# A change to a kernel

A Trainium2 kernel in raw Bass. Each change is traced through the code before it is run; then its result is given, and at the end why.

## The inputs

From the reference program:

~~~python
D_MODEL = 1024
BATCH = 1
SEQ = 256
DEPTH = 2
MEM_LEN = 256
MLA_HEADS = 8
MLA_NOPE = 64
MLA_ROPE = 32
MLA_V = 64
Q_LORA = 384
KV_LORA = 256
ROPE_THETA = 10000.0
Q_BLOCK = 128
HG_HEADS = 4
HG_KDIM = 128
HG_VDIM = 128
HG_CHUNK = 64
MEM_HEADS = 4
MEM_HDIM = 128
D_FF = 2816
N_BRANCH = 3
NORM_EPS = 1e-6
MLA_QK = MLA_NOPE + MLA_ROPE
HG_K = HG_HEADS * HG_KDIM
HG_V = HG_HEADS * HG_VDIM
MEM_W = MEM_HEADS * MEM_HDIM
IN_SPLITS = (Q_LORA, KV_LORA, MLA_ROPE, HG_K, HG_K, HG_V, HG_V, MEM_W, N_BRANCH * D_MODEL)
D_IN = sum(IN_SPLITS)
PLE_DIM = 256
NEG_INF = -1e30
NUM_BUCKETS = 32
MAX_DISTANCE = 128
A_HEADS = 4
A_HEAD_DIM = 64
A_QBLOCK = 128
B_HEADS = 8
B_GROUPS = 2
B_REP = B_HEADS // B_GROUPS
B_HEAD_DIM = 64
B_CMP_LEN = 32
B_CMP_STRIDE = 16
B_CMP_HIDDEN = 256
B_SEL_BLOCK = 64
B_SEL_TOPK = 16
B_WINDOW = 512
B_QBLOCK = 64
B_SEL_FORCE = 1e6
C_HEADS = 8
C_GROUPS = 2
C_REP = C_HEADS // C_GROUPS
C_HEAD_DIM = 64
C_WINDOW = 128
C_QBLOCK = 128
def setup_inputs(seed=0):
    out = dict(first_inputs(seed))
    for name, value in second_inputs(seed + 1).items():
        if name != "x":
            out[name + "_2"] = value
    return out
def setup_inputs(seed=0):
    import zlib
    import numpy as np
    out = dict(_drawn_inputs(seed))
    spreads = {}
    factors = {'ffn1_norm': 4.054,
     'mix_norm': 3.247,
     'q_lat_norm': 8.0,
     'kv_lat_norm': 8.0,
     'hg_out_norm': 6.089,
     'mem_norm': 8.0,
     'ffn2_norm': 4.488,
     'diff_subln_2': 2.749,
     'nsa_cmp_pos_2': 2.927,
     'swa_sinks_2': 8.0}
    for name, (base, spread) in spreads.items():
        noise = np.random.default_rng([zlib.crc32(name.encode()), seed]).standard_normal(out[name].shape)
        drawn = base * np.exp(spread * noise) if base else spread * noise
        out[name] = jnp.asarray(drawn.astype(out[name].dtype))
    for name, factor in factors.items():
        out[name] = (out[name] * factor).astype(out[name].dtype)
    return out
~~~

## The kernel

This version passes the check below. Parts that the changes do not touch are left out, as marked.

~~~python
import numpy as np
import concourse.bass as bass
from concourse import mybir
from concourse.alu_op_type import AluOpType as ALU
from contextlib import ExitStack
REGION_WORDS = 26420
TAIL = 24880
FP = mybir.dt.float32
FR = mybir.dt.float32r
I32 = mybir.dt.int32
ACT = mybir.ActivationFunctionType
AX = mybir.AxisListType
P = 128
T = 256
NT = T // P
D = 1024
DK = D // P
FF = 2816
FK = FF // P
DEPTH = 2
EPS = 1e-6
NEG = -1e30
MLA_H, NOPE, ROPE = 8, 64, 32
QK = NOPE + ROPE
Q_LORA, KV_LORA = 384, 256
HG_H, CHUNK = 4, 64
MEM_H = 4
LEVELS = 8
A_H = 4
N_CMP, CMP_STRIDE, CMP_LEN = 15, 16, 32
BUCKETS, BIAS_H = 32, 20
LAM_INIT = [0.8 - 0.6 * float(np.exp(-0.3 * l)) for l in range(DEPTH)]
TURN = (6.28125, 0.001934051513671875, 2.0 * float(np.pi) - 6.28125 - 0.001934051513671875)
BANKS = 8
BIAS_WRITES, BIAS_READS = 8, 4
# ... lines 36 to 42 stand in the diff
C_Q, C_KV, C_KR, C_HQ, C_HF, C_HI, C_HG, C_MQ, C_GATE = 0, 384, 640, 672, 1184, 1696, 2208, 2720, 3232
(D_AQ, D_AK, D_AV, D_BQ, D_BKC, D_BVC, D_BKS, D_BVS, D_BKW, D_BVW, D_BG, D_CQ, D_CK, D_CV,
 D_GATE) = (0, 512, 1024, 1536, 2048, 2176, 2304, 2432, 2560, 2688, 2816, 2840, 3352, 3480, 3608)
def blocks(qt):
    return min(N_CMP, ((qt + 1) * P - CMP_LEN) // CMP_STRIDE + 1)
class Tally:
    def __init__(self):
        self.n = {}
    def add(self, name, k=1):
        before = self.n.get(name, 0)
        self.n[name] = before + k
        return before
def constants():
    parts, at, n = [], {}, 0
    def put(name, a):
        nonlocal n
        full = np.zeros((P, a.shape[1]), np.float32)
        full[:a.shape[0]] = a
        parts.append(full)
        at[name] = n
        n += a.shape[1]
    put("ident", np.eye(P, dtype=np.float32))
    put("ones", np.ones((P, P), np.float32))
    s, t = np.arange(P)[:, None], np.arange(P)[None, :]
    put("pair0", (s == t).astype(np.float32))
    for l in range(LEVELS - 1):
        put(f"pair{l + 1}", ((s >> (l + 1) == t >> (l + 1)) & (s >> l & 1 == 0) & (t >> l & 1 == 1)).astype(np.float32))
    j = np.arange(2 * P)[None, :]
    put("causal", np.where(s - j + P >= 0, 0.0, NEG).astype(np.float32))
    swap = np.zeros((P, ROPE), np.float32)
    for i in range(ROPE // 2):
        swap[64 + ROPE // 2 + i, i] = -1.0
        swap[64 + i, ROPE // 2 + i] = 1.0
    put("swap", swap)
    freq = np.zeros((P, 1), np.float32)
    inv = (np.float32(10000.0) ** (-np.arange(0, ROPE, 2, dtype=np.float32) / np.float32(ROPE))).astype(np.float32)
    freq[64:96, 0] = np.concatenate([inv, inv])
    put("freq", freq)
    i = np.arange(2 * T)
    d = 255 - i
    m = np.maximum(d, 0)
    half = BUCKETS // 2
    large = half + (np.log(np.maximum(m, 1).astype(np.float32) / np.float32(half)) / np.float32(np.log(P / half))
                    * np.float32(BUCKETS - half)).astype(np.int32)
    bucket = np.where(m < half, m, np.minimum(large, BUCKETS - 1))
    hot = np.zeros((BUCKETS + 2, 2 * T), np.float32)
    hot[bucket, i] = 1.0
    hot[BUCKETS] = np.where(d < 0, NEG, 0.0)
    hot[BUCKETS + 1] = np.where((d >= P), NEG, 0.0)
    put("hot", hot)
    rows = np.zeros((2, BIAS_H), np.float32)
    rows[0] = 1.0
    rows[1, 12:] = 1.0
    mask_rows = np.zeros((P, BIAS_H), np.float32)
    mask_rows[BUCKETS:BUCKETS + 2] = rows
    put("mask_rows", mask_rows)
    put("eps", np.full((P, 1), EPS, np.float32))
    put("sees", (np.arange(P) >= CMP_LEN - 1).astype(np.float32)[:, None])
    return np.concatenate(parts, axis=1), at
def constant_places():
    return constants()[1]
VECS = {}
def pack_vectors(v):
    parts, n = [], 0
    def put(name, a):
        nonlocal n
        a = np.asarray(a, np.float32)
        full = np.zeros((P, a.shape[1]), np.float32)
        full[:a.shape[0]] = a
        parts.append(full)
        VECS[name] = n
        n += a.shape[1]
    def cols(a):
        return np.asarray(a).reshape(-1, P).T
    for l in range(DEPTH):
        for name in ("ffn1_norm", "mix_norm", "q_lat_norm", "kv_lat_norm", "hg_out_norm", "mem_norm", "ffn2_norm"):
            put(f"{name}{l}", cols(v[name][l]))
        for k in range(4):
            put(f"norm_g{l}{k}", cols(v["norm_g_2"][l, k]))
        put(f"subln{l}", cols(v["diff_subln_2"][l]))
# ... lines 123 to 131 left out
class Plan:
    def __init__(self):
# ... lines 134 to 138 left out
        self.place = []
        self.before = []
        self.after = []
# ... lines 142 to 147 left out
        self.words = []
# ... lines 149 to 162 left out
    def slab(self, last, dmas=1, split=False, words=SLOT, places=BASE, pooled=False):
        s = len(self.slab_last)
        place = min(places, key=self.free_at)
        before = self.latest[place]
        self.latest[place] = s
        self.place.append(place)
        self.before.append(before)
        self.after.append(self.idle_from[place])
# ... lines 171 to 173 left out
        self.words.append(words)
# ... lines 175 to 180 left out
    def slabs(self, name, per_slab, dmas=1, split=False, words=SLOT, places=BASE):
# ... lines 182 to 184 left out
        for n in per_slab:
            self.total += n
            self.slab(self.total - 1 if n else self.total, dmas, split, words, places)
# ... lines 188 to 239 left out
def make_plan():
    pl = Plan()
    def ffn(name, places, mixed=False):
# ... lines 243 to 245 left out
        for q in range(DK // 2):
            for t, kt in enumerate(PARTS):
# ... lines 248 to 250 left out
                pl.slabs(name + ".out", [2 if t == len(PARTS) - 1 else 0], split=True, words=kt * 256, places=over)
# ... lines 252 to 259 left out
    for l in range(DEPTH):
# ... lines 261 to 263 left out
        for i, (c, width, n) in enumerate(WIN1):
            pl.slabs(L + f"win{i}", [n], split=c != C_KR, words=DK * width, places=MIX if i > 2 else BASE)
# ... lines 266 to 269 left out
            if i >= PAIRS_AFTER:
                pl.products(L + f"pairs{i - PAIRS_AFTER}", 2)
        if l == 0:
            pl.products("bias", 1)
        pl.slabs(L + "uq", [4, 4], places=MIX)
        pl.products(L + f"pairs{LEVELS}", 1)
        pl.slabs(L + "uk", [8], places=MIX)
        pl.slabs(L + "uv", [2], places=MIX)
        pl.products(L + "swap", 5)
        pl.products(L + "hg.o", 2)
        pl.slabs(L + "hg.gate0", [2] * 2, split=True)
        pl.products(L + "hg.norm", 2)
        pl.slabs(L + "hg.gate1", [2] * 2, split=True)
        pl.slabs(L + "hg.out", [4, 4])
        attention(L + "mla", "mla")
        pl.products(L + "mem.norm", 1)
        pl.idle(3)
        pl.slabs(L + "mla.out", [4, 4], split=True, places=SIDE)
        pl.slabs(L + "mem.kv", [2] * 4, split=True, places=SIDE)
        pl.idle(5)
        attention(L + "mem", "mem", ENDS)
        pl.idle(4)
        pl.slabs(L + "mem.out", [4, 4], split=True, places=ENDS)
        pl.slabs(L + "wout", [2] * 2, places=FEED_1)
        pl.slabs(L + "wout", [2] * 2, split=True, places=FEED_1)
        ffn(L + "ffn2", FEED_1)
    for l in range(DEPTH):
        L = f"2.{l}."
        ffn(L + "ffn1", FEED_2, mixed=True)
        pl.idle(6, 7)
        for i, (kind, _, width, n) in enumerate(WIN2):
            places = MIX if i > 2 else BASE
            pl.slabs(L + f"win{i}", [n], dmas={"pairs": 4, "keys": 2, "values": 2}.get(kind, 1),
                     split=kind not in ("gate", "kv"), words=DK * width, places=places)
            if kind == "shift":
                pl.twice.append(len(pl.slab_last) - 1)
            if i == 0:
                pl.products(L + "mix.norm", 1)
            if i in CMP_AFTER:
                pl.slabs(L + f"cmp{CMP_AFTER[i]}", [1], places=MIX)
            if i in TURN_AFTER:
                pl.products(L + f"turn{TURN_AFTER.index(i)}", 1)
            if i == CMP2_AFTER:
                pl.slabs(L + "cmp.out", [2], dmas=2, places=MIX)
        attention(L + "A", "A")
        pl.products(L + "C.early0", 1)
        pl.products(L + "A.norm", 2)
        pl.slab_first[L + "C.early"] = len(pl.slab_last)
        pl.products(L + "C.early1", EARLY - 1)
        for m in range(0, EARLY - 1, 2):
            pl.slab(pl.first[L + "C.early1"] + m, split=True, pooled=True)
        pl.slabs(L + "A.out", [4, 4], split=True)
        attention(L + "B", "B")
        pl.idle(3)
        pl.slabs(L + "B.out", [4, 4], dmas=2, places=SIDE)
        attention(L + "C", "C", SIDE)
        pl.idle(4)
        pl.slabs(L + "C.out", [4, 4], dmas=2, places=SIDE)
        pl.slabs(L + "wout", [2] * 2, places=FEED_2)
        pl.slabs(L + "wout", [2] * 2, split=True, places=FEED_2)
        ffn(L + "ffn2", FEED_2)
        pl.slabs(L + "ple.p", [8], places=FEED_2)
        pl.products(L + "ple.norm", 1)
        pl.slabs(L + "ple.gate", [2] * 4, split=True, places=FEED_2)
    pl.products("2.final.norm", 1)
    return pl
def build(nc, w, vec_places, out, scratch_rows):
    pl = make_plan()
    first, slab_first = pl.first, pl.slab_first
    cst = constant_places()
    n_cst, n_vec = w["cst"].shape[1], w["vec"].shape[1]
    block1 = [f"1.{l}." for l in range(DEPTH)]
    block2 = [f"2.{l}." for l in range(DEPTH)]
    ctx = ExitStack()
    with ctx:
        def sb(name, shape, dt=FP):
            return ctx.enter_context(nc.sbuf_tensor(name, shape, dt))
        def sem(name):
            return ctx.enter_context(nc.semaphore(name))
        cst_sb = sb("cst_sb", [P, n_cst])
# ... lines 350 to 356 stand in the diff
            raw.append(sb(f"RAW{i}", [P, SLOT]))
            low.append(nc.alloc_sbuf_tensor_at(f"WL{i}", [P, SLOT], FR, offset=at))
            high.append(sb(f"WH{i}", [P, SLOT], FR))
        V = sb("V", [P, T])
        RSTD = sb("RSTD", [P, T])
        COS = sb("COS", [P, T])
        SIN = sb("SIN", [P, T])
        SILU = sb("SILU", [P, 2, T])
        TMP = sb("TMP", [P, 2, 512])
        LB = sb("LB", [P, 6, HG_H])
        LAM = sb("LAM", [P, 6, DEPTH])
        TAB = sb("TAB", [P, BIAS_H])
        RCOL = sb("RCOL", [P, NT])
# ... lines 370 to 375 stand in the diff
        def region(*shape):
            n = int(np.prod(shape))
            a = REGION[:, used[0]:used[0] + n]
            used[0] += n
            assert used[0] <= REGION_WORDS, used[0]
            if len(shape) == 2:
                return a.rearrange("p (a b) -> p a b", b=shape[1])
            if len(shape) == 3:
                return a.rearrange("p (a b c) -> p a b c", b=shape[1], c=shape[2])
            if len(shape) == 4:
                return a.rearrange("p (a b c d) -> p a b c d", b=shape[1], c=shape[2], d=shape[3])
            return a
        def overlay(name, shape, at, dt=FR):
            return nc.alloc_sbuf_tensor_at(name, shape, dt, offset=region_base + 4 * at)
        for i, at in OVERLAYS.items():
            raw.append(overlay(f"RAW{i}", [P, SLOT], at, FP))
# ... lines 392 to 400 stand in the diff
        ACC_2, SQX_2 = U[:, DK - 3, :], U[:, DK - 4, :]
        used[0] = 0
        GATE = region(DK, T)
        MRG = region(DK, T)
        OT = region(4, T)
        PT = region(3, 2, 512)
        S = region(3, 2, 2, 260)
        both = used[0]
        used[0] = both - 3 * 2 * 2 * 260 - 2 * 2 * 512
        MK, MV = region(4, T), region(NT, 512)
        used[0] = both - 2 * 2 * 2 * 260
        Z, HK = region(HG_H * T), region(HG_H * T)
        used[0] = both
        CQ, CKV = region(3, T), region(2, T)
        QH, KH = region(MLA_H, T), region(MLA_H, T)
        latent_at = used[0]
        VM = region(NT, 512)
        MQ = region(4, T)
        LAT = TMP[:, 1, T:2 * T]
        LATENT_SQ = REGION[:, latent_at:latent_at + 5 * T].rearrange("p (k t) -> p k t", t=T)
        memory_at = used[0]
        HQ, HGT, VH = region(HG_H, T), region(HG_H, T), region(NT, 512)
        MEM_SQ = REGION[:, memory_at:memory_at + DK * T].rearrange("p (k t) -> p k t", t=T)
        GS = region(HG_H * T)
        HG_SQ = GS.rearrange("p (k t) -> p k t", t=T)
        HX = region(2, HG_H * T)
        MEM = HX.rearrange("p a (b t) -> p (a b) t", t=T)
        assert used[0] == TAIL
        AT = region(HG_H, 3, P)
        RESET = REGION[:, used[0] - HG_H * 3 * P:used[0] - HG_H * 3 * P + HG_H * T]
# ... lines 431 to 437 stand in the diff
        BVS, BVW = BV[:, :, 0:P], BV[:, :, P:2 * P]
        BG = region(NT, 24)
        BLK = region(16, 30)
        GY, HID, HID2 = region(2, 30), region(2, 30), region(2, 30)
        BLK2 = region(16, 30)
        KCMP, VCMP = region(16), region(2, 64)
        WIN = region(BIAS_H, T)
        CS = region(3, 2, 16)
        PLE = MRG
        PIN = region(2, T)
        ps = ctx.enter_context(nc.psum_tensor("ps", [P, BANKS, 512], FP))
        ROWS = sb("ROWS", [P, 512])
        product_done = sem("product_done")
        evicted = [sem(f"evicted{b}") for b in range(BANKS)]
        weights_in = [sem(f"weights_in{i}") for i in range(PLACES)]
        inputs_in = sem("inputs_in")
        constants_read = sem("constants_read")
        gains_in = sem("gains_in")
        x_in = [sem(f"x_in{i}") for i in range(2)]
        x_squared = sem("x_squared")
        mem_in = sem("mem_in")
        mem_step = sem("mem_step")
        mem_high = sem("mem_high")
        mem_low = sem("mem_low")
        layer_in = sem("layer_in")
        windows_in = sem("windows_in")
        scratch_out = sem("scratch_out")
        result_out = sem("result_out")
        setup_done = sem("setup_done")
        angle_ready = sem("angle_ready")
        rope_ready = sem("rope_ready")
        squares_ready = sem("squares_ready")
        sum_ready = sem("sum_ready")
        weights_high = sem("weights_high")
        weights_low = sem("weights_low")
        weights_low_pool = sem("weights_low_pool")
        early_opened = sem("early_opened")
        u_full = sem("u_full")
        u_high = sem("u_high")
        u_low = sem("u_low")
        hidden_high = sem("hidden_high")
        hidden_low = sem("hidden_low")
        hidden_full = sem("hidden_full")
        gate_done = sem("gate_done")
        ple_added = sem("ple_added")
        ple_opened = sem("ple_opened")
        part_read = sem("part_read")
        mean_ready = sem("mean_ready")
        rstd_ready = sem("rstd_ready")
        normed = sem("normed")
        hidden_ready = sem("hidden_ready")
        max_ready = sem("max_ready")
        exp_done = sem("exp_done")
        probs_ready = sem("probs_ready")
        merged_ready = sem("merged_ready")
        merged_high = sem("merged_high")
        merged_low = sem("merged_low")
        roped = sem("roped")
        hg_vec = sem("hg_vec")
        hg_act = sem("hg_act")
        pair_ready = sem("pair_ready")
        keys_ready = sem("keys_ready")
        hg_opened = sem("hg_opened")
        hg_scaled = sem("hg_scaled")
        pairs_summed = sem("pairs_summed")
        result_ready = sem("result_ready")
        blocks_ready = sem("blocks_ready")
        opened = sem("opened")
        gelu_vec = sem("gelu_vec")
        gelu_act = sem("gelu_act")
        vec_step = sem("vec_step")
        act_step = sem("act_step")
        block = ctx.enter_context(nc.Block())
        def sums(kind, i, b, keys):
            if kind == "B":
                return CS[:, i % 3, :, keys] if b == 0 else S[:, i % 3, b - 1, :, keys]
            return S[:, i % 3, 0, :, keys]
        def early_gate(m):
            return SILU[:, m, :] if m < 2 else PIN[:, m - 2, :]
        def hidden_rows(kv):
# ... lines 518 to 532 left out
        def wait_weights(eng, s):
            eng.wait_ge(weights_in[pl.place[s]], pl.slab_in[s])
        def slot(s, kt, width):
            return raw[pl.place[s]][:, 0:kt * width].rearrange("p (k n) -> p k n", n=width)
        def once(s, order, **n):
            return raw[pl.place[s]][:, SLOT // 2:SLOT].rearrange(order, **n)
# ... lines 539 to 542 left out
        def raw_ap(s):
            if s in pl.twice:
                return once(s, "p (b d) -> p b d", d=64).unsqueeze(2).broadcast_to([P, SLOT // P, 2, 64])
            return raw[pl.place[s]][:, 0:pl.words[s]]
# ... lines 547 to 551 left out
        def part_high(s):
            return high[pl.place[s]][:, 0:pl.words[s]]
        def part_low(s):
            return low[pl.place[s]][:, 0:pl.words[s]]
# ... lines 556 to 567 left out
        def _(sp):
# ... lines 569 to 585 left out
            def load(s, *pairs):
                room(s)
                for dst, src in pairs:
                    sp.dma_start(dst, src).then_inc(weights_in[pl.place[s]], 16)
# ... lines 590 to 733 left out
        def _(pe):
# ... lines 735 to 949 left out
            for l, L in enumerate(block1):
# ... lines 951 to 1053 left out
                halves(L + "mla.out", 4, (OTH, OTL), attention_numbers(first[L + "mla"], "mla")[3])
# ... lines 1055 to 1072 left out
                halves(L + "mem.out", 4, (OTH, OTL), attention_numbers(first[L + "mem"], "mem")[3])
                project_out(L + "wout")
                ffn(L + "ffn2")
            for l, L in enumerate(block2):
# ... lines 1077 to 1150 left out
                halves(L + "A.out", 4, (NAH, NAL), [])
# ... lines 1152 to 1154 left out
                def b_scores(i):
                    q = [BQ[64 * g:64 * g + 64, i // 2, i % 2 * P:(i % 2 + 1) * P] for g in range(2)]
# ... lines 1157 to 1170 left out
                attention(L + "C", "C",
                          lambda i: [[(CQ2[64 * g:64 * g + 64, i // 2, i % 2 * P:(i % 2 + 1) * P], CK2[64 * g:64 * g + 64, 0:(i % 2 + 1) * P])
# ... lines 1173 to 1517 left out
        def _(dve):
# ... lines 1519 to 1671 left out
            def attention(name, kind, scale, window=None, lam=None, sinks=None):
# ... lines 1673 to 1731 left out
                def outputs(i):
# ... lines 1733 to 1738 left out
                    if kind in ("mla", "mem"):
                        part = slice(2 * j, 2 * j + 2) if kind == "mem" else j
                        link(v_.tensor_copy(OTH[:, part, q], src))
                        v_.tensor_tensor(OTL[:, part, q], src, OTH[:, part, q].bitcast(FP), ALU.subtract).then_inc(evicted[o[i] % BANKS], 1)
# ... lines 1743 to 2044 left out
            for l, L in enumerate(block2):
# ... lines 2046 to 2083 left out
                for i, (kind, c, width, count) in enumerate(WIN2):
# ... lines 2085 to 2089 left out
                    if kind in ("tiles", "pairs"):
                        for c0, dst in ((D_CQ, CQ2), (D_BQ, BQ), (D_AK, AK), (D_AQ, AQ)):
# ... lines 2092 to 2134 left out
                link(v_.tensor_copy(NAH[:], OT))
                v_.tensor_tensor(NAL[:], OT, NAH[:].bitcast(FP), ALU.subtract).then_inc(normed, 1)
# ... lines 2137 to 2197 left out
~~~

## The check

Each version is built for the chip and then run in the instruction-level simulator with its race detector on. The run must end, and the outputs must be finite and agree with the reference within bounds. A version can fail by a data race, a semaphore race, a deadlock, NaN or inf, wrong values, a read of memory that it has not written, or a refusal by the build. The simulator fills memory that was never written with NaN and refuses most reads of bytes that still belong to an earlier tile.

## Change 1, to the kernel above

~~~diff
--- before.py
+++ after.py
@@ -36,7 +36,8 @@
 SLOT = 2048
 GAINS = 8
 BASE = (0, 1, 2)
-OVERLAYS = {3: 11312, 4: 15408, 5: 19504, 6: 0, 7: 4096}
+OVERLAYS = {3: 11344, 4: 15440, 5: 19536, 6: 16, 7: 4112}
+ROUND, MOVING, STILL = 512, 448, 0
 FEED_1, FEED_2, MIX, SIDE, ENDS = BASE + (3, 4, 5), BASE + (3, 4), BASE + (6, 7), BASE + (3,), BASE + (3, 5)
 PLACES = len(BASE) + len(OVERLAYS)
 PARTS = (8, 8, 6)
@@ -350,7 +351,13 @@
         vec_sb = sb("vec_sb", [P, n_vec])
         X = sb("X", [P, DK, T])
         U = sb("U", [P, DK, T])
+        def gap(name, place):
+            words = (place - (nc.sbuf_base + 31) // 32 * 32) % ROUND // 4
+            if words:
+                sb(name, [P, words])
+        gap("GAP_U", MOVING)
         UH, UL = sb("UH", [P, DK, T], FR), sb("UL", [P, DK, T], FR)
+        gap("GAP_W", STILL)
         raw, low, high = [], [], []
         for i in BASE:
             at = (nc.sbuf_base + 31) // 32 * 32
@@ -370,6 +377,7 @@
         JOINED = sb("JOINED", [P, 2, DK])
         MX = sb("MX", [P, 3, 3, 2])
         SUM = sb("SUM", [P, 3, 3, 2])
+        gap("GAP_R", MOVING)
         region_base = (nc.sbuf_base + 31) // 32 * 32
         REGION = sb("REGION", [P, REGION_WORDS])
         used = [0]
@@ -392,9 +400,9 @@
             low.append(overlay(f"WL{i}", [P, SLOT], at))
             high.append(overlay(f"WH{i}", [P, SLOT], at + SLOT))
         HH, HL = overlay("HH", [P, FK, T], 0), overlay("HL", [P, FK, T], FK * T)
-        OTH, OTL = overlay("OTH", [P, 4, T], 2 * DK * T), overlay("OTL", [P, 4, T], TAIL)
+        OTH, OTL = overlay("OTH", [P, 4, T], 2 * DK * T), overlay("OTL", [P, 4, T], TAIL + 80)
         MH, ML = overlay("MH", [P, DK, T], 5120), overlay("ML", [P, DK, T], 8192)
-        NAH, NAL = overlay("NAH", [P, 4, T], 12336), overlay("NAL", [P, 4, T], 13360)
+        NAH, NAL = overlay("NAH", [P, 4, T], 12288), overlay("NAL", [P, 4, T], 13312)
         MEMH, MEML = overlay("MEMH", [P, DK, T], TAIL - 2 * DK * T), overlay("MEML", [P, DK, T], TAIL - DK * T)
         HF = U[:, 0:2, :]
         ACC, SQX = U[:, DK - 1, :], U[:, DK - 2, :]
@@ -431,7 +439,9 @@
         KR = SILU
         used[0] = both
         AQ, AK, AV = region(4, T), region(4, T), region(NT, 512)
-        BQ, CQ2 = region(4, T), region(4, T)
+        BQ = region(4, T)
+        region(32)
+        CQ2 = region(4, T)
         KC2, VC2 = region(2, T), region(2, T)
         BKS, BKW, CK2 = region(T), region(T), region(T)
         BV, CV2 = region(NT, 2 * P), region(NT, P)
~~~

### Trace

**1. The hunks.**
- Constants: `OVERLAYS` places 3, 4, 5 move up 32 words and places 6, 7 move up 16. `ROUND, MOVING, STILL` are new.
- `gap` is added after `U`, with `GAP_U` before `UH`/`UL` and `GAP_W` before the weight slots.
- `GAP_R` is added before `REGION`.
- `OTL` moves from `TAIL` to `TAIL + 80`. `NAH`/`NAL` move from 12336/13360 to 12288/13312.
- Block 2 layout: `region(32)` goes between `BQ` and `CQ2`, so all from `CQ2` on shifts by 32 words.

No semaphore, wait, PSUM bank or instruction changes.

**2. `gap`.** `(place - (nc.sbuf_base + 31) // 32 * 32) % ROUND // 4` starts from a multiple of 32. Both 448 and 0 are multiples of 32, so each gap is a whole number of 32-byte units, at most 480 bytes. Zero is skipped by `if words`. `sb` is defined above, the names are distinct and the shapes are two-dimensional. `region_base` is computed after `GAP_R`, so `REGION` and its overlays share one base. `at` for the base slots is likewise computed after `GAP_W`. No gap tensor is ever read.

**3. Space, in bytes.** `constants()` gives 128+128+1024+256+32+1+512+20+1+1 = 2103 words, 8412 bytes, padded to 8416.
- `X`, `U`: 16384. `UH`, `UL`: 16384.
- `GAP_W`: two 8192-byte tensors from 448 mod 512 end at 448, so 64.
- `RAW` and `WH`, three of each: 49152.
- `V`, `RSTD`, `COS`, `SIN`, `SILU`, `TMP`: 10240.
- `LB` 96, `LAM` 64, `TAB` 96, `RCOL` 32, `JOINED` 64, `MX` 96, `SUM` 96: 544. That leaves 32 mod 512, so `GAP_R` is 416.
- `REGION`: 105680. `ROWS`: 2048.

The sum is 209328, plus `vec_sb`, plus `GAP_U` (at most 480). The Trainium skill's SBUF page gives about 208 KiB usable, 212992 bytes. That leaves at least about 3,000 bytes, about 750 words, for `vec_sb`. The printed norms need about 150 words, and lines 123 to 131 are left out. The fit cannot be fully closed, but it looks comfortable.

**4. Region sums.** The common part is `GATE` 0–2048, `MRG` –4096, `OT` –5120, `PT` –8192, `S` –11312, so `both` is 11312. Block 1 then runs `CQ` –12080, `CKV` –12592, `QH` –14640, `KH` –16688, `VM` –17712, `MQ` –18736, `HQ` –19760, `HGT` –20784, `VH` –21808, `GS` –22832, `HX` –24880. The assertion against `TAIL` holds. `AT` ends at 26416.

Block 2 now runs `AQ` –12336, `AK` –13360, `AV` –14384, `BQ` –15408, pad –15440, `CQ2` –16464, `KC2` –16976, `VC2` –17488, `BKS`/`BKW`/`CK2` –18256, `BV` –18768, `CV2` –19024, `BG` –19072, `BLK` –19552, `GY`/`HID`/`HID2` –19732, `BLK2` –20212, `KCMP`/`VCMP` –20356, `WIN` –25476, `CS` –25572, `PIN` –26084. That is under 26420. `region(32)` has one dimension and reaches `return a`.

**5. Do the overlay places collide?** Each is 4096 words: 6 is 16–4112, 7 is 4112–8208, 3 is 11344–15440, 4 is 15440–19536, 5 is 19536–23632. They are disjoint. `HH`/`HL` end at 11264, below place 3.

**6. Place 3 against `CQ2`.** Attention C's slabs use `SIDE` before attention C has read all of `CQ2`. Without the pad, place 3 would cover 15408–15440 of `CQ2`. With `region(32)`, `CQ2` begins at 15440, exactly where place 3 ends. `BQ` lies inside place 3, as before, and `pl.idle(3)` follows `attention(L + "B", "B")`. The collision is avoided exactly.

**7. Place 3 in block 1.** It gains `KH` words 15408–15440, the start of head 3. `pl.idle(3)` stands after the mla attention and `mem.norm`, when every head's scores are done on the PE. The extra words die with the rest.

**8. Places 4 and 5.** Place 4 returns after `pl.idle(4)`, behind mem attention in block 1 and C in block 2. `CQ2` to `CV2` are dead by then. Place 5 gains 23600–23632, the first 32 words of `MEM[:, 3]`, also `MEML`. Previously it ended exactly at that tile. `pl.idle(5)` comes after the `mem.kv` slabs, whose products are the readers, and before that place 5 is last used in the feed-forward. If the memory load waits separately per tile, those lines are left out; nothing printed shows such a split.

**9. Place 7 over `S`.** The high part is 6160–8208, so its last 16 words land on `S[:, 0, 0, 0, 0:16]` and on the start of `ML`. Could `S` be written while a MIX slab is live? The last MIX slab is `uv` in block 1 and `cmp.out` in block 2. Both precede attention in the plan. Scores come from later PE products, and the TensorE page says matmuls start and complete in program order, so an eviction waiting on a score follows the last read of the slab. In the other direction, `S` and `ML` are last read before `ffn`, and `pl.idle(6, 7)` follows block 2's `ffn1`. Block 1's corresponding lines are left out. `Z` starts at 11312 − 2080 = 9232 and `MV` ends at 8192, so the hg buffers stay clear of the new 16 words.

**10. Place 6 over `OT`.** It gains `OT`/`OTH` words 4096–4112. Place 7 already covered all of `OT`, so `OT` could not be live across place 7's slabs. A difference arises only if `OT` is first written between the last slab of place 7 and the last of place 6. The printed writer is `outputs`, after attention products, and `hg.o` is planned after `uv`. Both follow every MIX slab. Scratch use of `OT` in omitted lines cannot be checked.

**11. `OTL` at 24960–25984.** The overlay sits inside `REGION` and misses `MEML`, which ends at 24880. It covers parts of `AT` heads 0 to 2 (24880–26032), as the old position did. `hg.o` precedes mla attention on the PE. `RESET` belongs to the same hg phase. In block 2 it crosses `WIN`, `CS` and `PIN`, which the old place also touched. `OTL`'s last reader is `mem.out` in block 1.

**12. `NAH` 12288–13312, `NAL` 13312–14336.** `NAH` now takes the last 48 words of `AQ`, and `NAL` the last 48 of `AK`. The source `OT` is complete only after all A outputs, so every score matmul reading `AQ` and `AK` has finished. `C.early` writes `SILU` and `PIN`, not these. `BQ` starts at 14384, above `NAL`. `NAH` and `NAL` do not overlap, and `A.out` finishes before place 3 loads again after `pl.idle(3)`.

**13. Alignment and operands.** All new overlay offsets are multiples of 64 bytes from a 32-byte-aligned base, so fp32 and float32r alignment holds. Place 3 lands at 448 + 320 = 256 mod 512 rather than `STILL`, which concerns speed only. Dtypes, partitions and shapes are unchanged.

**14. Weighing.** No printed line yields a fault. The riskiest new access is place 7's high half writing 8192–8208 under `S` and `ML`, closed by the plan order `pl.slabs(L + "uv", ...)` before attention and by `pl.idle(6, 7)` after the feed-forward. Next are `OT` under place 6 and the unseen `vec_sb` width. The deliberate `region(32)` guards the one overlap that would have mattered. The forecast is a pass, with residual risk of a race in omitted waits.

Verdict before the run: it passes the check (chance of passing: 85 in 100).

### Result

The version passed the check. It also gave the right result on a Trainium2 chip.

## Why change 1 passed

A near version failed with a data race:

~~~text
RaceCondition: Single-core race (core 0)
READ(REGION) without proper synchronization with prior op WRITE(WH3_54) which is Activation instruction #1000, but this READ is only synchronized with Activation instructions through #997.
Prior Instruction I-26378 : ACT Activation wait:S[weights_in3]>=608 out=[dt.float32r@WH3_54_set:[[2048, 128], [1, 2048]]] in=[dt.float32@RAW3_52_set:[[2048, 128], [1, 2048]], 0, 1, 0] func=ActivationFunctionType.Copy  update:S[weights_high]++1
[cut]
~~~

From that version to this one:

~~~diff
--- before.py
+++ after.py
@@ -401,7 +401,7 @@
             high.append(overlay(f"WH{i}", [P, SLOT], at + SLOT))
         HH, HL = overlay("HH", [P, FK, T], 0), overlay("HL", [P, FK, T], FK * T)
-        OTH, OTL = overlay("OTH", [P, 4, T], 2 * DK * T), overlay("OTL", [P, 4, T], TAIL)
+        OTH, OTL = overlay("OTH", [P, 4, T], 2 * DK * T), overlay("OTL", [P, 4, T], TAIL + 80)
         MH, ML = overlay("MH", [P, DK, T], 5120), overlay("ML", [P, DK, T], 8192)
-        NAH, NAL = overlay("NAH", [P, 4, T], 12336), overlay("NAL", [P, 4, T], 13360)
+        NAH, NAL = overlay("NAH", [P, 4, T], 12288), overlay("NAL", [P, 4, T], 13312)
         MEMH, MEML = overlay("MEMH", [P, DK, T], TAIL - 2 * DK * T), overlay("MEML", [P, DK, T], TAIL - DK * T)
         HF = U[:, 0:2, :]
@@ -440,5 +440,7 @@
         used[0] = both
         AQ, AK, AV = region(4, T), region(4, T), region(NT, 512)
-        BQ, CQ2 = region(4, T), region(4, T)
+        BQ = region(4, T)
+        region(32)
+        CQ2 = region(4, T)
         KC2, VC2 = region(2, T), region(2, T)
         BKS, BKW, CK2 = region(T), region(T), region(T)
~~~

The place most likely to break was the top edge of weight place 3. With `OVERLAYS` putting it at 11344, `RAW3` covers 11344–13392 and `WH3`, at `at + SLOT`, covers 13392–15440.

Without a pad, `BQ` ends at 15408 and `CQ2` starts there, so the last 32 words of `WH3` are the first 32 of `CQ2`. Attention C's own gate slabs go through `SIDE`, which includes place 3, after `pl.idle(3)`, and the Activation engine writes the high part of one into `WH3`. That point is behind attention B, but attention C still reads `CQ2`. Now `region(32)` starts `CQ2` at 15440, exactly where `WH3` ends.

The near version lacks that pad. Its message has a `READ(REGION)` synchronized only through Activation #997, against the Activation write #1000 of all 2048 words of `WH3_54`. The reader is not named, but of the lines that differ only the pad moves tensors of `REGION`, and `CQ2` is the only one it takes out from under `WH3`.

The `OTL` and `NAH`/`NAL` moves do not explain the message: these are overlays under their own names, and neither changes the reach of `WH3` or the place of `CQ2`. In the kernel before the change, place 3 started at 11312 and ended at 15408, which kept `CQ2` clear.

The deciding rule, that an overlay slot may cover only bytes dead for its whole use, comes from the code's layout and plan; the message confirms the race.

The trace in hindsight. The forecast was right, and step 6 decided it: place 3 ends at 15440, where the padded `CQ2` begins. The near version's race fits that step.

The region sums and the 48-word overlaps recount correctly. Step 3 pads the other tensors to 32 bytes but not `REGION`: 105680 is 16 bytes short of a multiple of 32, so with `ROWS` aligned the sum is 209344 and the margin at least about 3,000 bytes, or about 750 words. That does not change its conclusion.

Step 9 rests on unseen `CMP2_AFTER` and `WIN2` when it names `cmp.out` as block 2's last MIX slab, since later `win` slabs also use `MIX`. Steps 8 and 10 leave the memory load and scratch use of `OT` to omitted lines. Step 3 leaves the width of `vec_sb` open. The build and the race-checked run settle these doubts for this version: it fits, and no race was reported. The chip run gave the right result.

To carry over. When overlay weight slots are shifted for alignment, recompute both ends of each slot, including the high half at `at + SLOT`, and check the newly covered words against tensors still read after the plan's `idle` point.
